# A change to a kernel

A Trainium2 kernel in raw Bass. Each change is traced through the code before it is run; then its result is given, and at the end why.

## The inputs

From the reference program:

~~~python
D_MODEL = 1024
BATCH = 1
SEQ = 256
DEPTH = 2
CHUNK = 64
Q_BLOCK = 128
NORM_EPS = 1e-6
N_MIXERS = 2
N_GDN_LAYERS = (DEPTH + 1) // 2
N_MLA_LAYERS = DEPTH // 2
GDN_K_HEADS = D_MODEL // 128
GDN_V_HEADS = 2 * GDN_K_HEADS
GDN_HEAD_K = 128
GDN_HEAD_V = 128
GDN_CONV = 4
GDN_KEY_DIM = GDN_K_HEADS * GDN_HEAD_K
GDN_VAL_DIM = GDN_V_HEADS * GDN_HEAD_V
GDN_CONV_DIM = 2 * GDN_KEY_DIM + GDN_VAL_DIM
GDN_IN_DIM = GDN_CONV_DIM + GDN_VAL_DIM + 2 * GDN_V_HEADS
MLA_HEADS = D_MODEL // 128
MLA_Q_RANK = 3 * D_MODEL // 8
MLA_KV_RANK = D_MODEL // 4
MLA_NOPE = 128
MLA_ROPE = 64
MLA_V = 128
MLA_IN_DIM = MLA_Q_RANK + MLA_KV_RANK + MLA_ROPE
ROPE_BASE = 10000.0
D_FF = -(-8 * D_MODEL // (3 * 256)) * 256
N_MIXERS_2 = 4
HEAD_DIM = 64
GW = D_MODEL // N_MIXERS_2
HG = GW // HEAD_DIM
CG = GW // HG
DQ = HEAD_DIM // 2
RW_DECAY_RANK = 32
RW_A_RANK = 32
RW_GATE_RANK = 64
RW_GN_EPS = 64e-5
SG_CHUNK = 128
D_FF_2 = 2816
FFN_CONV = 3
ROPE_THETA = 10000.0
EPS = 1e-6
def setup_inputs(seed=0):
    out = dict(first_inputs(seed))
    for name, value in second_inputs(seed + 1).items():
        if name != "x":
            out[name + "_2"] = value
    return out
def setup_inputs(seed=0):
    import zlib
    import numpy as np
    out = dict(_drawn_inputs(seed))
    spreads = {}
    factors = {'norm_ffn': 2.951,
     'gdn_out_norm': 4.093,
     'mla_q_norm': 8.0,
     'mla_kv_norm': 8.0,
     'final_norm': 2.727,
     'norm1_g_2': 2.977,
     'norm2_g_2': 2.784,
     'rw_w_up_2': 3.499,
     'rw_a0_2': 8.0,
     'rw_k_k_2': 64.0,
     'rw_k_a_2': 7.242,
     'rw_ln_g_2': 39.442,
     'rw_ln_b_2': 64.0,
     'df_lam_q1_2': 8.0,
     'df_lam_k1_2': 8.0,
     'df_lam_q2_2': 8.0,
     'df_lam_k2_2': 8.0,
     'df_q_g_2': 8.0,
     'df_k_g_2': 8.0,
     'df_sub_g_2': 31.332,
     'sg_b_2': 7.246,
     'sg_ln_g_2': 8.0,
     'sg_ln_b_2': 39.668,
     'fx_q_g_2': 8.0,
     'fx_k_g_2': 8.0,
     'fx_f_b_2': 19.24,
     'ffn_conv_b_2': 7.267}
    for name, (base, spread) in spreads.items():
        noise = np.random.default_rng([zlib.crc32(name.encode()), seed]).standard_normal(out[name].shape)
        drawn = base * np.exp(spread * noise) if base else spread * noise
        out[name] = __import__('jax').numpy.asarray(drawn.astype(out[name].dtype))
    for name, factor in factors.items():
        out[name] = (out[name] * factor).astype(out[name].dtype)
    return out
~~~

## The kernel

This version passes the check below. Parts that the changes do not touch are left out, as marked.

~~~python
import math
from contextlib import ExitStack
import numpy as np
import concourse.bass as bass
from concourse import mybir
F32 = mybir.dt.float32
I32 = mybir.dt.int32
F32R = mybir.dt.float32r
OP = mybir.AluOpType
ACT = mybir.ActivationFunctionType
AX = mybir.AxisListType
D = 1024
DFF = 2816
NF = DFF // 128
EPS = 1e-6
SLOTW = 2048
NSLOT = 6
UNIT = 1024
NUNIT = 4
NR = 2 * NF * 256
def _cols(w, lists):
    a = np.concatenate([w[:, lo:hi] for lo, hi in lists], axis=1)
    k, n = a.shape
    return a.reshape(k // 128, 128, n).transpose(1, 0, 2).reshape(128, -1)
def _rows(w, k0, k1):
    n = w.shape[1]
    return w[128 * k0:128 * k1].reshape(k1 - k0, 128, n).transpose(1, 0, 2).reshape(128, -1)
BASE = 2048
def stream_plan():
    P = []
    def colblocks(key, get, kt, blocks):
        for i, lists in enumerate(blocks):
            n = sum(h - l for l, h in lists)
            P.append(((key, i), kt * n, lambda I, get=get, lists=lists: _cols(get(I), lists)))
    def rowblocks(key, get, kt):
        for i in range(0, kt, 2):
            j = min(kt, i + 2)
            P.append(((key, i // 2), (j - i) * 1024, lambda I, get=get, i=i, j=j: _rows(get(I), i, j)))
    def ffn(key, up, down):
        colblocks(key + "u", up, 8, [[(o_ + 256 * i, o_ + 256 * i + 256)] for i in range(NF // 2) for o_ in (0, DFF)])
        rowblocks(key + "d", down, NF)
    g = lambda I: I["gdn_w_in"][0]
    colblocks("ba", g, 8, [[(6144, 6176)]])
    colblocks("qk", g, 8, [[(256 * i, 256 * i + 256)] for i in range(8)])
    colblocks("v", g, 8, [[(256 * i, 256 * i + 256)] for i in range(8, 16)])
    colblocks("z", g, 8, [[(256 * i, 256 * i + 256)] for i in range(16, 24)])
    rowblocks("go", lambda I: I["gdn_w_out"][0], 16)
    ffn("f0", lambda I: I["ffn_w_gate_up"][0], lambda I: I["ffn_w_down"][0])
    colblocks("mi", lambda I: I["mla_w_in"][0], 8, [[(0, 512)], [(512, 704)]])
    colblocks("mq", lambda I: I["mla_w_q_up"][0], 3, [[(192 * h, 192 * h + 128) for h in range(4)],
                                                     [(192 * h, 192 * h + 128) for h in range(4, 8)],
                                                     [(192 * h + 128, 192 * h + 192) for h in range(8)]])
    colblocks("mk", lambda I: I["mla_w_kv_up"][0], 2, [[(256 * h, 256 * h + 128) for h in range(8)]])
    colblocks("mv", lambda I: I["mla_w_kv_up"][0], 2, [[(256 * h + 128, 256 * h + 256) for h in range(4 * n, 4 * n + 4)]
                                                      for n in range(2)])
    rowblocks("mo", lambda I: I["mla_w_out"][0], 8)
    ffn("f1", lambda I: I["ffn_w_gate_up"][1], lambda I: I["ffn_w_down"][1])
    for l in range(2):
        colblocks(f"ada{l}", lambda I, l=l: I["ada_w_2"][l], 8, [[(512 * i, 512 * i + 512)] for i in range(12)])
        P.append(((f"misc{l}", 0), 768, lambda I, l=l: np.concatenate([
            np.concatenate([I["rw_w_up_2"][l], I["rw_a_up_2"][l], I["rw_g_up_2"][l]], axis=0),
            I["sg_w_2"][l].transpose(1, 0, 2).reshape(128, 512)], axis=1)))
        colblocks(f"win{l}", lambda I, l=l: I["w_in_2"][l], 8,
                  [[(256 * i, min(896, 256 * i + 256))] for i in range(4)] + [[(896 + 512 * i, min(2948, 1408 + 512 * i))] for i in range(5)])
        rowblocks(f"wo{l}", lambda I, l=l: I["w_out_2"][l], 8)
        ffn(f"g{l}", lambda I, l=l: I["ffn_up_2"][l], lambda I, l=l: I["ffn_down_2"][l])
    return P
def col_plan():
    c = lambda f: (lambda I: f(I).reshape(-1, 128).T)
    P = []
    for l in range(2):
        P += [(("nmix", l), 8, c(lambda I, l=l: I["norm_mix"][l])), (("nffn", l), 8, c(lambda I, l=l: I["norm_ffn"][l]))]
    P += [("conv", 128, c(lambda I: I["gdn_conv_w"][0])), ("gon", 1, c(lambda I: I["gdn_out_norm"][0])),
          ("mqn", 3, c(lambda I: I["mla_q_norm"][0])), ("mkn", 2, c(lambda I: I["mla_kv_norm"][0])),
          ("cond", 8, c(lambda I: I["c_2"][0]))]
    for l in range(2):
        for k, n, name in [("n1", 8, "norm1_g_2"), ("n2", 8, "norm2_g_2"), ("mu", 7, "rw_mu_2"), ("w0", 2, "rw_w0_2"),
                           ("a0", 2, "rw_a0_2"), ("kk", 2, "rw_k_k_2"), ("ka", 2, "rw_k_a_2"), ("rk", 2, "rw_r_k_2"),
                           ("fcw", 132, "ffn_conv_2"), ("fcb", 44, "ffn_conv_b_2")]:
            P.append(((k, l), n, c(lambda I, name=name, l=l: I[name][l])))
        P.append((("adab", l), 48, c(lambda I, l=l: I["ada_b_2"][l])))
        P.append((("sgb", l), 4, lambda I, l=l: I["sg_b_2"][l].T))
    return P
def row_plan():
    P = [("alog", 16, lambda I: I["gdn_a_log"][0]), ("dtb", 16, lambda I: I["gdn_dt_bias"][0]),
         ("fin", 1024, lambda I: I["final_norm"])]
    for l in range(2):
        for k, n, name in [("lng", 256, "rw_ln_g_2"), ("lnb", 256, "rw_ln_b_2"), ("lq1", 32, "df_lam_q1_2"),
                           ("lk1", 32, "df_lam_k1_2"), ("lq2", 32, "df_lam_q2_2"), ("lk2", 32, "df_lam_k2_2"),
                           ("dqg", 32, "df_q_g_2"), ("dkg", 32, "df_k_g_2"), ("dsg", 64, "df_sub_g_2"),
                           ("slg", 256, "sg_ln_g_2"), ("slb", 256, "sg_ln_b_2"), ("fqg", 64, "fx_q_g_2"),
                           ("fkg", 64, "fx_k_g_2"), ("ffb", 4, "fx_f_b_2")]:
            P.append(((k, l), n, lambda I, name=name, l=l: I[name][l]))
    return P
def constants():
    i = np.arange(128)[:, None]
    j = np.arange(128)[None, :]
    f = lambda m: m.astype(np.float32)
    same = i // 64 == j // 64
    C = {"ident": f(i == j), "ones": f(i >= 0) * f(j >= 0), "bd": f(same), "incU": f(same & (i <= j)),
         "strL": f(same & (j < i)), "strU": f(same & (i < j)), "tril": f(j <= i),
         "last": f(i == 64 * (j // 64) + 63)}
    for l in range(6):
        b = 2 ** l
        m = (i // (2 * b) == j // (2 * b)) & ((i // b) % 2 == 1) & ((j // b) % 2 == 0)
        if l == 0:
            C["M0"] = f(m)
        C[f"MT{l}"] = f(m.T)
    C["causal"] = f(j > i) * np.float32(-1e30)
    C["chunk"] = f(j // 64 > i // 64) * np.float32(-1e30)
    C["q4"] = f(i // 32 == np.arange(4)[None, :])
    C["h2"] = f(i // 64 == np.arange(2)[None, :])
    inv = 1.0 / (np.float32(10000.0) ** (np.arange(0, 32, 2, dtype=np.float32) / np.float32(32)))
    ang = np.arange(256, dtype=np.float32)[:, None] * inv.astype(np.float32)[None, :]
    for nm, fn in (("cosB", np.cos), ("sinB", np.sin)):
        C[nm] = fn(ang.astype(np.float64)).astype(np.float32).reshape(2, 128, 16).transpose(1, 0, 2).reshape(128, 32)
    freq = np.float32(10000.0) ** (-np.arange(0, 64, 2, dtype=np.float32) / np.float32(64))
    C["freq"] = np.broadcast_to(freq.astype(np.float32), (128, 32)).copy()
    return C
CONST_ORDER = ["ident", "ones", "bd", "incU", "strL", "strU", "tril", "last", "M0"] + [f"MT{l}" for l in range(6)] + \
              ["causal", "chunk", "q4", "h2", "cosB", "sinB", "freq"]
CONST_W = {**{k: 128 for k in CONST_ORDER}, "q4": 4, "h2": 2, "cosB": 32, "sinB": 32, "freq": 32}
MARKS = []
NAMES = []
PEC = [0]
class Engine:
    def __init__(self, sem):
        self.sem, self.n, self.seen, self.q = sem, 0, {}, []
        self.chained = True
    def op(self, fn, *after, chain=None, inc=True):
        waits = []
        need = {}
        for t in _flat(after):
            if t[1] > need.get(id(t[0]), (None, 0))[1]:
                need[id(t[0])] = t
        if chain is None:
            chain = self.chained
        if chain and self.n:
            need[id(self.sem)] = (self.sem, max(self.n, need.get(id(self.sem), (None, 0))[1]))
        for k, t in need.items():
            if self.seen.get(k, 0) < t[1]:
                self.seen[k] = t[1]
                waits.append(t)
        self.q.append((waits, fn, self.sem if inc else None))
        if inc:
            self.n += 1
            return (self.sem, self.n)
        return (self.sem, self.n + 1)
    @property
    def now(self):
        return (self.sem, self.n)
    def play(self, eng):
        for waits, fn, sem in self.q:
            for s, v in waits:
                eng.wait_ge(s, v)
            ins = fn(eng)
            if sem is not None:
                ins.then_inc(sem, 1)
def _flat(x):
    for t in x:
        if t is None:
            continue
        if not (len(t) == 2 and isinstance(t[1], int)):
            yield from _flat(t)
        elif t[1] > 0:
            yield t
class Slot:
    def __init__(self, ap, sem=None):
        self.ap, self.sem, self.uses, self.ready = ap, sem, 0, None
        self._free, self.held = None, False
    @property
    def free(self):
        return self._free
    @free.setter
    def free(self, tokens):
        self._free, self.held = tokens, False
class Turns:
    def __init__(self, slots):
        self.slots, self.i = slots, 0
    def __call__(self):
        for _ in self.slots:
            s = self.slots[self.i % len(self.slots)]
            self.i += 1
            if not s.held:
                s.held = True
                return s
        raise RuntimeError("every slot is held")
def weave(gens, width):
    gens = list(gens)
    active = []
    while gens or active:
        while gens and len(active) < width:
            active.append(gens.pop(0))
        for g in list(active):
            try:
                next(g)
            except StopIteration:
                active.remove(g)
            yield
def run_all(gen):
    for _ in gen:
        pass
def build_program(nc, A, out, STOP=99):
    ctx = ExitStack()
    with ctx:
        sb = lambda name, n, dt=F32: ctx.enter_context(nc.sbuf_tensor(name, [128, n], dt))
        nsem = [0]
        def sem(name):
            return ctx.enter_context(nc.semaphore(name))
        x = sb("x_sb", 2048)
        x3 = x[:, :].rearrange("p (t n) -> p t n", t=2)
        hTh, hTl = (sb(n, 2048, F32R)[:, :].rearrange("p (k n) -> p k n", k=8) for n in ("hTh", "hTl"))
        cw = sum(CONST_W.values())
        cst = sb("cst", cw)
        C = {}
        o = 0
        for k in CONST_ORDER:
            C[k] = cst[:, o:o + CONST_W[k]]
            o += CONST_W[k]
        ncol = sum(n for _, n, _ in col_plan())
        colt = sb("colt", ncol)
        COL = {}
        o = 0
        for k, n, _ in col_plan():
            COL[k] = colt[:, o:o + n]
            o += n
        LROW = 1412
        rowt = sb("rowt", LROW)
        ROW = {}
        o = 0
        for k, n, _ in row_plan():
            if k in (("lng", 0), ("lng", 1)):
                o = 0
            ROW[k] = rowt[:, o:o + n]
            o += n
        assert o == LROW
        ring = [sb(f"ring{i}", SLOTW) for i in range(NSLOT)]
        wh = [sb(f"wh{i}", UNIT, F32R) for i in range(NUNIT)]
        wl = [sb(f"wl{i}", UNIT, F32R) for i in range(NUNIT)]
        posi = sb("posi", 2, I32)
        small = sb("small", 656)
        modc = sb("modc", 96)
        used = 2048 + 4096 + cw + ncol + LROW + NSLOT * SLOTW + 2 * NUNIT * UNIT + 2 + 656 + 96
        NAR = (229344 - BASE) // 4 - used - 8
        with nc.sbuf_tensor("arena", [128, NAR], F32) as arena:
            pass
        with nc.sbuf_tensor("arena_head", [128, NAR - NR], F32):
            with nc.sbuf_tensor("acts", [128, NR], F32R) as acts:
                pass
        class Arena:
            def __init__(self, at=0):
                self.at = at
            def __call__(self, n):
                a = arena[:, self.at:self.at + n]
                self.at += n
                assert self.at <= NAR, (self.at, NAR)
                return a
        class Pieces:
            def __init__(self, *aps):
                self.aps = [[ap, 0] for ap in aps]
            def __call__(self, n):
                for p in self.aps:
                    if p[1] + n <= p[0].shape[1]:
                        p[1] += n
                        return p[0][:, p[1] - n:p[1]]
                raise RuntimeError(f"no room for {n}: {[(p[0].shape[1], p[1]) for p in self.aps]}")
        psum = [ctx.enter_context(nc.psum_tensor(f"ps{i}", [128, 512], F32)) for i in range(8)]
        bank = Turns([Slot(p[:, :]) for p in psum])
        T, S, V, G = (Engine(sem(f"s_{n}0")) for n in ("pe", "act", "dve", "pool"))
        Q = Engine(None)
        slots = Turns([Slot(ring[i][:, :], sem(f"s_ring{i}")) for i in range(NSLOT)])
        s_par = sem("s_par")
        s_out = sem("s_out")
        s_row = sem("s_row")
        phase_no = [0]
        def barrier():
            phase_no[0] += 1
            MARKS.append(PEC[0])
            import sys as _s
            NAMES.append(_s._getframe(1).f_code.co_name+':'+str(_s._getframe(1).f_lineno))
            toks = [e.now for e in (T, S, V, G)]
            for e, nm in ((T, "pe"), (S, "act"), (V, "dve"), (G, "pool")):
                for s, v in toks:
                    if v and e.seen.get(id(s), 0) < v:
                        e.seen[id(s)] = v
                        e.q.append(([(s, v)], None, None))
            return toks
        def play(E, eng):
            for waits, fn, sm in E.q:
                for s, v in waits:
                    eng.wait_ge(s, v)
                if fn is None:
                    continue
                ins = fn(eng)
                if sm is not None:
                    ins.then_inc(sm, 1)
        def dma(dst, src, s, v):
            Q.q.append(([], lambda e: e.dma_start(dst, src).then_inc(s, v), None))
        dma(x3, A["x"].rearrange("(t p) n -> p t n", p=128), s_par, 16)
        dma(colt[:, :], A["colp"], s_par, 16)
        dma(cst[:, :], A["cst"], s_par, 16)
        dma(rowt[:, 0:1056], A["rowp"][:, 0:1056].to_broadcast([128, 1056]), s_par, 16)
        dma(posi[:, :], A["posi"], s_par, 16)
        PAR = (s_par, 80)
        plan = stream_plan()
        offs = {}
        o = 0
        for key, width, _ in plan:
            offs[key] = (o, width)
            o += 128 * width
        taken = []
        def weights(key, part=0):
            if part == 0:
                taken.append(key)
            off, width = offs[key]
            s = slots()
            s.uses += 1
            src = A["ws"][off:off + 128 * width].rearrange("(p n) -> p n", p=128)[:, SLOTW * part:min(width, SLOTW * part + SLOTW)]
            width = src.shape[1]
            waits = list(_flat([s.free]))
            Q.q.append((waits, lambda e, s=s, src=src, width=width: e.dma_start(s.ap[:, 0:width], src).then_inc(s.sem, 16), None))
            s.ready = (s.sem, 16 * s.uses)
            return s
        units = Turns([Slot((wh[i], wl[i])) for i in range(NUNIT)])
        lo_turn = [0]
        def halves(hi, lo, src, *after, E=None, EH=None):
            a = cp(hi, src, *after, E=EH or S, chain=False)
            b = tt(lo, src, hi, OP.subtract, a, *after, E=E, chain=False)
            return [a, b]
        def unit(src, free_of=None, pool=0):
            u = units()
            k, n = src.shape[1], src.shape[2]
            hi, lo = (w[:, 0:k * n].rearrange("p (k n) -> p k n", k=k) for w in u.ap)
            lo_turn[0] += 1
            e = G if pool and lo_turn[0] % pool == 0 else V
            u.ready = halves(hi, lo, src, u.free, free_of.ready, E=e)
            u.hi, u.lo = hi, lo
            return u
        def mm3(o_, lh, ll, rh, rl, *after, start, stop, inc):
            mm(o_, lh, rh, *after, start=start, stop=False, inc=False)
            mm(o_, lh, rl, start=False, stop=False, inc=False)
            return mm(o_, ll, rh, start=False, stop=stop, inc=inc)
        def unchained(on):
            for e in (S, V, G):
                e.chained = not on
        def mm(o_, l, r, *after, start=True, stop=True, inc=None):
            PEC[0] += 2 if l.dtype == F32 else 1
            return T.op(lambda e: e.matmul(o_, l, r, start=start, stop=stop), *after, chain=False,
                        inc=stop if inc is None else inc)
        def tr(o_, i_, *after, inc=True):
            k = i_.shape[0]
            PEC[0] += 1
            return T.op(lambda e: e.transpose(o_, i_, C["ident"][0:k, 0:k]), *after, chain=False, inc=inc)
        def act(o_, i_, f, *after, scale=1.0, bias=0.0, accum=None, chain=None):
            return S.op(lambda e: e.activation(o_, i_, f, bias=bias, scale=scale, accum_out=accum), *after, chain=chain)
        def tt(o_, a, b, op, *after, E=None, chain=None):
            return (E or V).op(lambda e: e.tensor_tensor(o_, a, b, op), *after, chain=chain)
        def ts(o_, a, s1, s2, op0, op1, *after, E=None, chain=None):
            if s2 is None:
                return (E or V).op(lambda e: e.tensor_scalar(o_, a, s1, None, op0), *after, chain=chain)
            return (E or V).op(lambda e: e.tensor_scalar(o_, a, s1, s2, op0, op1), *after, chain=chain)
        def stt(o_, a, s, b, op0, op1, *after, chain=None):
            return V.op(lambda e: e.scalar_tensor_tensor(out=o_, in0=a, scalar=s, in1=b, op0=op0, op1=op1), *after, chain=chain)
        def cp(o_, a, *after, E=None, chain=None):
            E = E or V
            if E is S:
                return act(o_, a, ACT.Copy, *after, chain=chain)
            return E.op(lambda e: e.tensor_copy(o_, a), *after, chain=chain)
        def rec(o_, a, *after, chain=None):
            return V.op(lambda e: e.reciprocal(o_, a), *after, chain=chain)
        def red(o_, a, op, *after, chain=None):
            return V.op(lambda e: e.tensor_reduce(o_, a, AX.X, op), *after, chain=chain)
        def zero(o_, *after, E=None, v=0.0):
            return (E or G).op(lambda e: e.memset(o_, v), *after)
        def bc(ap, shape):
            return ap.to_broadcast(shape)
        def rsqrt(buf, *after):
            a = act(buf, buf, ACT.Sqrt, *after)
            return rec(buf, buf, a)
        def v4(ap):
            return ap.rearrange("p (h n) -> p h n", h=4)
# ... lines 382 to 421 left out
        def free_bank():
            while all(s_.held for s_ in bank.slots):
                yield
            return bank()
        def main_bank():
            while all(s_.held for s_ in bank.slots):
                tick()
            return bank()
        def tick():
            for g in list(live):
                try:
                    next(g)
                except StopIteration:
                    live.remove(g)
            if hooks:
                try:
                    next(hooks[0])
                except StopIteration:
                    hooks.pop(0)
        def flush():
            while live or hooks:
                tick()
# ... lines 444 to 523 left out
        def residual(t, n, ps, tok):
            v = x3[:, t, 512 * n:512 * n + 512]
            return tt(v, v, ps, OP.add, tok, chain=False)
# ... lines 527 to 559 left out
        def gdn():
# ... lines 561 to 573 left out
            def cb_ba(t, ps, tok):
                bad.append(cp(ba[:, t, :], ps, tok))
                return bad[-1]
# ... lines 577 to 622 left out
            def cb_qk(f, c, b, tok):
                d = yield from conv(f, c, b, tok, qk[:, f:f + c, :], None)
                kq_tok.append(d)
# ... lines 626 to 643 left out
            def cb_z(f, c, b, tok):
                b.free = act(zT[:, f:f + c, :], b.ap.rearrange("p (j n) -> p j n", j=2), ACT.Silu, tok)
                zdone.append(b.free)
                yield
# ... lines 648 to 709 left out
            def buffers(take, last):
                f4 = lambda: [v4(take(512)) for _ in range(2)]
                B = {n: f4() for n in ("d", "e", "A", "AT", "X", "XT", "Q", "G", "kd", "VN")}
                B["H"] = v4(last(512))
                B["zero"] = [zero(B["VN"][i], E=G) for i in range(2)]
                B["prev"] = None
                return B
            spot = [0]
            def in_ring(n):
                i, o_ = divmod(spot[0], SLOTW)
                spot[0] += n
                return ring[i][:, o_:o_ + n]
            al3 = Arena(base)
            BS = [buffers(al3, in_ring), buffers(in_ring, in_ring)]
            def heads4(sg, B):
# ... lines 725 to 788 left out
                for c in range(4):
                    t, hf = c // 2, c % 2
                    ps_ = slice(64 * hf, 64 * hf + 64)
                    cc = slice(64 * hf, 64 * hf + 64)
                    b1 = yield from free_bank()
                    for h in range(4):
                        a = mm(v4(b1.ap)[:, h, :], Bd[t][:, h, :], H[:, h, :], tH, tw[t], b1.free)
                    yield
                    tv = b1.free = tt(VN[hf][ps_], BAT[t][ps_], v4(b1.ap)[ps_], OP.subtract, a, tu[t], vfree[hf])
                    if hf == 0:
                        bo = yield from free_bank()
                    yield
                    if c < 3:
                        b2 = yield from free_bank()
                        for h in range(4):
                            a2 = mm(v4(b2.ap)[:, h, :], Bkd[t][:, h, :], VN[hf][:, h, :], tkd[t], tv, b2.free)
                    for h in range(4):
                        mm(v4(bo.ap)[:, h, cc], H[:, h, :], BG[t][:, h, cc], tqd[t], tH, bo.free, start=True, stop=False, inc=False)
                        a3 = mm(v4(bo.ap)[:, h, cc], VN[hf][:, h, :], BQ[t][:, h, cc], tQ[t], tv, start=False)
                    vfree[hf] = a3
                    yield
                    if c < 3:
                        for h in range(4):
                            tH = stt(H[:, h, :], H[:, h, :], egl[:, c, h:h + 1], v4(b2.ap)[:, h, :], OP.mult, OP.add, a2, a3, eg)
                        b2.free = tH
                    if hf == 1:
                        bo.free = cp(oT[:, hs, 128 * t:128 * t + 128], v4(bo.ap), a3, tu, E=S)
                    yield
                B["prev"] = [e.now for e in (T, S, V, G)]
            unchained(True)
            def pair(i):
                yield from heads4(i, BS[i])
                yield from heads4(i + 2, BS[i])
# ... lines 822 to 850 left out
            def gate_out():
                for f in range(0, 16, 2):
                    b = bank()
                    for j in range(2):
                        a2 = mm(b.ap[:, 256 * j:256 * j + 256], bc(C["ident"][0:16, f + j:f + j + 1], [16, 128]), rT[0:16, :],
                                a, b.free)
                    zz = zT[:, f:f + 2, :]
                    d = tt(zz, zz, oT[:, f:f + 2, :], OP.mult, ga, gb_, E=G)
                    b.free = d = tt(zz, zz, b.ap.rearrange("p (j n) -> p j n", j=2), OP.mult, a2, d)
                    yield halves(oh[:, f:f + 2, :], ol[:, f:f + 2, :], zz, d)
            go_ = gate_out()
            tk_ = {}
            def oh_tok(k):
                if k not in tk_:
                    tk_[k] = tk_[k + 1] = next(go_)
                return tk_[k]
# ... lines 867 to 871 left out
        HH = [acts[:, i * NF * 256:(i + 1) * NF * 256].rearrange("p (f n) -> p f n", f=NF) for i in range(2)]
# ... lines 873 to 881 left out
            def load(i):
                w = ada_slots[i % 3]
                off = offs[(f"ada{l}", i // 2)][0]
                src = A["ws"][off:off + 128 * 4096].rearrange("(p n) -> p n", p=128)[:, 2048 * (i % 2):2048 * (i % 2) + 2048]
                waits = list(_flat([w.free]))
                w.uses += 1
                Q.q.append((waits, lambda e, s=w, src=src: e.dma_start(s.ap, src).then_inc(s.sem, 16), None))
                w.ready = (w.sem, 16 * w.uses)
                if i % 2 == 0:
                    taken.append((f"ada{l}", i // 2))
# ... lines 892 to 935 left out
            def cb(i, c, b, tok):
                if i % 4 == 0:
                    s_ = st["s"] = sg()
                    s_.ready = b.free = act(s_.ap, b.ap, ACT.Silu, tok, s_.free)
                    return
                s_ = st["s"]
                f = 2 * (i // 4)
                d = b.free = tt(s_.ap, s_.ap, b.ap, OP.mult, tok, s_.ready)
                yield
                s3 = s_.ap.rearrange("p (j n) -> p j n", j=2)
                s_.free = halves(HH[0][:, f:f + 2, :], HH[1][:, f:f + 2, :], s3, d, E=G)
                dn.append(s_.free)
# ... lines 948 to 955 left out
        def rope_pairs(dst, src, cos, sin, tmp, x1, x2, y1, y2, *after):
            a = tt(y1, x1, cos, OP.mult, *after)
            a = tt(tmp, x2, sin, OP.mult, a)
            a = tt(y1, y1, tmp, OP.subtract, a)
            a = tt(y2, x1, sin, OP.mult, a)
            a = tt(tmp, x2, cos, OP.mult, a)
            return tt(y2, y2, tmp, OP.add, a)
        def softmax(s_sb, scale, tok, sl):
            mx = sl[:, 0:1]
            a = red(mx, s_sb, OP.max, tok)
            a = ts(mx, mx, -scale, None, OP.mult, None, a)
            yield
            a = act(s_sb, s_sb, ACT.Exp, a, scale=scale, bias=mx, accum=sl[:, 1:2])
            yield
            return rec(sl[:, 1:2], sl[:, 1:2], a)
# ... lines 971 to 977 left out
                def cb_mi(t, ps, tok, c0=c0, cn=cn):
                    done.append(cp(pj[:, t, c0:c0 + cn], ps, tok))
                    return done[-1]
# ... lines 981 to 1046 left out
            def cbq(i, c, b, tok):
                b.free = cp(qn[:, i:i + c, :], b.ap.rearrange("p (j n) -> p j n", j=2), tok, E=S)
                qd.append(b.free)
                yield
# ... lines 1051 to 1053 left out
            def cb_qr(t, ps, tok):
                xr = ps.rearrange("p (h n two) -> p h n two", h=8, two=2)
                yr = qr[:, t, :].rearrange("p (h n two) -> p h n two", h=8, two=2)
                cb_ = bc(cosM[:, t, :].unsqueeze(1), [128, 8, 32])
                sb_ = bc(sinM[:, t, :].unsqueeze(1), [128, 8, 32])
                tm = tmp[:, 0:256].rearrange("p (h n) -> p h n", h=8)
                qrd.append(rope_pairs(None, None, cb_, sb_, tm, xr[:, :, :, 0], xr[:, :, :, 1], yr[:, :, :, 0], yr[:, :, :, 1],
                                      tok, trig))
                return qrd[-1]
# ... lines 1063 to 1071 left out
            def cbk(i, c, b, tok):
                b.free = cp(kn[:, i:i + c, :], b.ap.rearrange("p (j n) -> p j n", j=2), tok, E=S)
                qd.append(b.free)
                yield
# ... lines 1076 to 1079 left out
                def cbv(t, ps, tok, n=n):
                    qd.append(cp(vt[:, t, 512 * n:512 * n + 512], ps, tok))
                    return qd[-1]
# ... lines 1083 to 1133 left out
        def final_norm():
            al = Arena()
            junk = al(1024)
            st = small[:, 0:2]
            for i in range(2):
                a = act(junk, x3[:, i, :], ACT.Square, accum=st[:, i:i + 1])
            a = ts(st, st, 1.0 / D, EPS, OP.mult, OP.add, a)
            a = rsqrt(st, a)
            for i in range(2):
                a = stt(x3[:, i, :], x3[:, i, :], st[:, i:i + 1], ROW["fin"], OP.mult, OP.mult, a)
            barrier()
            layer_rows(0)
        def layer_rows(l):
            ends_ = [e.now for e in (T, S, V, G)]
            c0 = 1056 + LROW * l
            Q.q.append((ends_, lambda e: e.dma_start(rowt[:, :], A["rowp"][:, c0:c0 + LROW].to_broadcast([128, LROW]))
                        .then_inc(s_row, 16), None))
        def layer2(l):
            R = lambda k: ROW[(k, l)]
            K = lambda k: COL[(k, l)]
# ... lines 1154 to 1160 left out
            def gate_row(gate, c0):
                for n in range(2):
                    b = bank()
                    for k in range(4):
                        a2 = mm(b.ap[:, 128 * k:128 * k + 128], bc(mc[:, c0 + 4 * n + k:c0 + 4 * n + k + 1], [128, 128]), C["ident"],
                                b.free)
                    b.free = cp(gate[:, 512 * n:512 * n + 512], b.ap, a2, E=S)
                return b.free
# ... lines 1169 to 1189 left out
            def cb(i, c, b, tok):
                p3 = b.ap.rearrange("p (j n) -> p j n", j=2)
                a = [ts(pa[:, i + j, :], p3[:, j, :], mu1[:, i + j:i + j + 1], None, OP.mult, None, tok, tmu) for j in range(c)]
                a = [stt(pa[:, i + j, 1:256], p3[:, j, 0:255], K("mu")[:, i + j:i + j + 1], pa[:, i + j, 1:256],
                         OP.mult, OP.add, a[j]) for j in range(c)]
                b.free = a
                pad.extend(a)
                yield
# ... lines 1198 to 1212 left out
                def cbp(t, ps, tok, blk=blk, cn=cn):
                    ptd.append(cp(pt[:, t, 512 * blk:512 * blk + cn], ps, tok, E=S if t else V))
                    return ptd[-1]
# ... lines 1216 to 1245 left out
            def gated(t, n, ps, tok):
                s_ = gb()
                v = x3[:, t, 512 * n:512 * n + 512]
                a = tt(s_.ap, ps, gate[:, 512 * n:512 * n + 512], OP.mult, tok, s_.free)
                s_.free = tt(v, v, s_.ap, OP.add, a)
                return a
# ... lines 1252 to 1358 left out
        def diff_attention(l, R, K, lam_init, pt, yt, al, pre):
# ... lines 1360 to 1392 left out
            for h in range(8):
                tk = ts(kp[:, h, :], kT[:, h // 4, :], C["q4"][:, h % 4:h % 4 + 1], None, OP.mult, None, ds, E=G)
            sc = float(32) ** -0.5
            sbf = Turns([Slot(al(512)) for _ in range(3)])
# ... lines 1397 to 1399 left out
            def head(q, h):
# ... lines 1401 to 1404 left out
                for j in range(2):
                    m = 2 * h + j
                    a = mm(b.ap[:, 256 * j:256 * j + n], qT[:, m // 4, qs], kp[:, m, 0:n], ds, tk, b.free)
                yield
                s3 = ss.ap.rearrange("p (j n) -> p j n", j=2)
# ... lines 1410 to 1451 left out
        def forgetting(l, R, K, pt, yt, al, pre):
# ... lines 1453 to 1463 left out
            FT = small[:, 400:656]
# ... lines 1465 to 1477 left out
            FR = junk.rearrange("p t n -> p (t n)").rearrange("p (h n) -> p h n", h=4)
# ... lines 1479 to 1496 left out
            for h in range(4):
                tk = ts(kp[:, h, :], kT[:, h // 2, :], C["h2"][:, h % 2:h % 2 + 1], None, OP.mult, None, ds, E=G)
            sc = float(64) ** -0.5
            MARKS.append(PEC[0]); NAMES.append('fx heads start')
            stt_ = Turns([Slot(small[:, 240 + 4 * i:244 + 4 * i]) for i in range(4)])
            ptb = Turns([Slot(al(256)) for _ in range(3)])
            def head(q, h):
# ... lines 1504 to 1506 left out
                b = yield from free_bank()
                a = mm(b.ap[:, 0:n], qT[:, h // 2, qs], kp[:, h, 0:n], ds, tk, b.free)
                yield
                a2 = stt(ss.ap[:, 0:n], b.ap[:, 0:n], sc, FR[:, h, 0:n], OP.mult, OP.subtract, a, z9, ss.free, st_.free)
# ... lines 1511 to 1531 left out
                yield
                b.free = cp(yt[:, q, 768 + 64 * h:832 + 64 * h], b.ap[:, 0:64], a)
            yield from weave([head(q, h) for q in range(2) for h in range(4)], 3)
        def rwkv(l, R, K, misc, pa, yt, al, pre):
            f2 = lambda: al(512).rearrange("p (g n) -> p g n", g=2)
            flat = lambda ap: ap.rearrange("p h n -> p (h n)")
            two = lambda ap: flat(ap).rearrange("p (t n) -> p t n", t=2)
            r, k, v, lo = pa[:, 0:2, :], pa[:, 2:4, :], pa[:, 4:6, :], pa[:, 6, :]
            a0 = act(lo[0:32, :], lo[0:32, :], ACT.Tanh, pre)
            a1 = act(lo[64:128, :], lo[64:128, :], ACT.Sigmoid, pre)
            lw, aa, gg = f2(), f2(), al(512).rearrange("p (t n) -> p t n", t=2)
            kk, kf, sq, rs_ = f2(), f2(), f2(), al(512)
            for g in range(2):
                a = ts(kk[:, g, :], k[:, g, :], K("kk")[:, g:g + 1], None, OP.mult, None, pre)
            a = tt(sq, kk, kk, OP.mult, a)
            yield
            b = yield from free_bank()
            tn = mm(b.ap, C["bd"], sq, a, b.free)
            b1 = yield from free_bank()
            for g in range(2):
                w1 = mm(b1.ap[:, 256 * g:256 * g + 256], misc[0:32, 128 * g:128 * g + 128], lo[0:32, :], a0, pre, b1.free)
            yield
            tn = b.free = ts(rs_, b.ap, 1e-24, None, OP.max, None, tn)
            for g in range(2):
                e1 = b1.free = act(lw[:, g, :], b1.ap[:, 256 * g:256 * g + 256], ACT.Sigmoid, w1, bias=K("w0")[:, g:g + 1])
            b2 = yield from free_bank()
            for g in range(2):
                w2 = mm(b2.ap[:, 256 * g:256 * g + 256], misc[32:64, 128 * g:128 * g + 128], lo[32:64, :], pre, b2.free)
            yield
            tn = act(rs_, rs_, ACT.Sqrt, tn)
            s1 = ts(lw, lw, -math.exp(-0.5), None, OP.mult, None, e1)
            for g in range(2):
                e2 = b2.free = act(aa[:, g, :], b2.ap[:, 256 * g:256 * g + 256], ACT.Sigmoid, w2, bias=K("a0")[:, g:g + 1])
            b3 = yield from free_bank()
            for t in range(2):
                w3 = mm(b3.ap[:, 256 * t:256 * t + 256], lo[64:128, 128 * t:128 * t + 128], misc[64:128, 0:256], a1, pre, b3.free)
            yield
            tn = rec(rs_, rs_, tn)
            lc = f2()
            for g in range(2):
                for c in range(4):
                    s2 = V.op(lambda e, g=g, c=c: e.tensor_tensor_scan(lc[:, g, 64 * c:64 * c + 64], C["ones"][:, 0:64],
                                                                       lw[:, g, 64 * c:64 * c + 64], 0.0, OP.mult, OP.add), s1)
            yield
            tkk = tt(kk, kk, rs_.rearrange("p (g n) -> p g n", g=2), OP.mult, tn)
            e3 = b3.free = cp(gg, b3.ap.rearrange("p (t n) -> p t n", t=2), w3, E=S)
            el, en = f2(), f2()
            t1 = act(el, lc, ACT.Exp, s2)
            t2 = act(en, lc, ACT.Exp, s2, scale=-1.0)
            t3 = tt(lw, lc, lw, OP.subtract, s2)
            t3 = act(lw, lw, ACT.Exp, t3)
            yield
            tkf = []
            for g in range(2):
                a = ts(kf[:, g, :], aa[:, g, :], 1.0, K("ka")[:, g:g + 1], OP.subtract, OP.mult, e2)
                tkf.append(stt(kf[:, g, :], kf[:, g, :], 1.0, k[:, g, :], OP.add, OP.mult, a, pre))
            bb = aa
            tbb = tt(bb, kk, aa, OP.mult, tkf, tkk)
            rk = sq
            for g in range(2):
                trk = stt(rk[:, g, :], r[:, g, :], K("rk")[:, g:g + 1], kf[:, g, :], OP.mult, OP.mult, tkf, tkk)
            yield
            b = yield from free_bank()
            for g in range(2):
                for t in range(2):
                    a2 = mm(b.ap[:, 4 * t + 2 * g:4 * t + 2 * g + 2], rk[:, g, 128 * t:128 * t + 128], C["h2"], trk, b.free)
            pc = small[:, 296:304].rearrange("p (c g) -> p c g", c=4)
            tpc = cp(pc, el[:, :, 63:256:64].rearrange("p g c -> p c g"), t1)
            tr_ = tt(r, r, el, OP.mult, t1, trk)
            tkt = tt(kf, kf, en, OP.mult, t2, trk)
            yield
            bon = small[:, 288:296].rearrange("p (t n) -> p t n", t=2)
            tbon = b.free = cp(bon, b.ap[:, 0:8].rearrange("p (t n) -> p t n", t=2), a2)
            tbt = tt(bb, bb, en, OP.mult, tbb)
            tat = tt(kk, kk, lw, OP.mult, t3, tbb)
            alld = [tr_, tkt, tbt, tat]
            yield
            pads = {}
            for nm, src in (("b", bb), ("k", kf)):
                for hf in range(2):
                    dst = f2()
                    for g in range(2):
                        tpad = ts(dst[:, g, :], src[:, g, :], C["h2"][:, hf:hf + 1], None, OP.mult, None, tbt, tkt, E=G)
                    pads[(nm, hf)] = dst
            vk, kt_, bt_, at2 = el, en, sq, lw
            tk = []
            for src, dst in ((v, vk), (kf, kt_), (bb, bt_), (kk, at2)):
                b = yield from free_bank()
                for g in range(2):
                    for t in range(2):
                        a = tr(b.ap[:, 256 * t + 128 * g:256 * t + 128 * g + 128], src[:, g, 128 * t:128 * t + 128], alld, pre, b.free)
                yield
                b.free = cp(two(dst), b.ap.rearrange("p (t n) -> p t n", t=2), a, alld, tbon, tpc, E=S)
                tk.append(b.free)
            vk, kt_, bt_, at2 = two(vk), two(kt_), two(bt_), two(at2)
            f4 = lambda: [v4(al(512)) for _ in range(2)]
            BA, BAT, BP, BY, BAk, BRb = (f4() for _ in range(6))
            BRk = [v4(rs_), v4(flat(lc))]
            pm = [v4(flat(pads[(nm, hf)])) for nm in "bk" for hf in range(2)]
            BX, BXT = pm[0:2], pm[2:4]
            tA, tAT, tAk, tRb, tRk = ([None] * 2 for _ in range(5))
            msk = lambda m: bc(C[m].unsqueeze(1), [128, 4, 128])
            for dst, lst, nm, other, mask, swap in ((BA, tA, "b", kk, "strL", False), (BAk, tAk, "k", kk, "strU", True),
                                                    (BRb, tRb, "b", r, "incU", True), (BRk, tRk, "k", r, "incU", True)):
                for t in range(2):
                    cs = slice(128 * t, 128 * t + 128)
                    b = yield from free_bank()
                    for h in range(4):
                        p_, o_ = pads[(nm, h % 2)][:, h // 2, cs], other[:, h // 2, cs]
                        lastp = mm(v4(b.ap)[:, h, :], p_ if swap else o_, o_ if swap else p_, alld, tpad, b.free)
                    yield
                    lst[t] = b.free = tt(dst[t], v4(b.ap), msk(mask), OP.mult, lastp)
                    if dst is BA:
                        b = yield from free_bank()
                        for h in range(4):
                            a = tr(v4(b.ap)[:, h, :], BA[t][:, h, :], tA[t], b.free)
                        tAT[t] = b.free = cp(BAT[t], v4(b.ap), a, E=S)
            txt = [None] * 2
            def inverse(t):
                txt[t] = yield from invert(BA[t], BAT[t], BX[t], BXT[t], BP[t], BY[t], [tA[t], lastp], tAT[t])
            MARKS.append(PEC[0]); NAMES.append('rw inverse start')
            yield from weave([inverse(0), inverse(1)], 2)
            MARKS.append(PEC[0]); NAMES.append('rw inverse end')
            uu, wT, av = two(BA[0]), flat(BP[0]).rearrange("p (g n) -> p g n", g=2), two(BX[0])
            H = flat(BAT[0])[:, 0:256].rearrange("p (g n) -> p g n", g=2)
            tmpH = flat(BAT[0])[:, 256:512].rearrange("p (g n) -> p g n", g=2)
            SA = [flat(BAT[1])[:, 256 * i:256 * i + 256].rearrange("p (g n) -> p g n", g=2) for i in range(2)]
            z = two(BP[1])
            tH = zero(H, txt, E=V)
            tz = [zero(SA[i], txt, E=G) for i in range(2)] + [zero(z, txt, E=G)]
            b = yield from free_bank()
            for t in range(2):
                for h in range(4):
                    a = mm(b.ap[:, 256 * t + 64 * h:256 * t + 64 * h + 64], BAk[t][:, h, :], vk[:, t, 64 * h:64 * h + 64], tk, tAk, b.free)
            yield
            tav = b.free = cp(av, b.ap.rearrange("p (t n) -> p t n", t=2), a, txt)
            tw = []
            for g in range(2):
                b = yield from free_bank()
                for t in range(2):
                    for hf in range(2):
                        a = mm(b.ap[:, 256 * t + 128 * hf:256 * t + 128 * hf + 128], at2[:, t, 128 * g:128 * g + 128],
                               BXT[t][:, 2 * g + hf, :], tk, txt, b.free)
                yield
                b4 = b.ap.rearrange("p (t j n) -> p t j n", t=2, j=2)
                for hf in range(2):
                    ps_ = slice(64 * hf, 64 * hf + 64)
                    b.free = cp(wT[ps_, g, :].rearrange("p (t n) -> p t n", t=2), b4[ps_, :, hf, :], a, txt, E=S)
                tw.append(b.free)
            b = yield from free_bank()
            for t in range(2):
                for h in range(4):
                    a2 = mm(b.ap[:, 256 * t + 64 * h:256 * t + 64 * h + 64], BXT[t][:, h, :], av[:, t, 64 * h:64 * h + 64], tav, txt, b.free)
            yield
            tu = b.free = cp(uu, b.ap.rearrange("p (t n) -> p t n", t=2), a2, txt)
            yb = two(BX[1])
            af, ay, ty = [None] * 2, [None] * 2, []
            for c in range(4):
                t, hf = c // 2, c % 2
                ps_ = slice(64 * hf, 64 * hf + 64)
                b1 = yield from free_bank()
                for g in range(2):
                    a = mm(b1.ap[:, 128 * g:128 * g + 128], wT[:, g, 128 * t:128 * t + 128], H[:, g, :], tH, tw, b1.free)
                vz = z[:, hf, :]
                if c < 3:
                    zz = cp(vz[ps_], vk[ps_, t, :], tz, tk, af[hf], E=G)
                yield
                s1 = b1.free = stt(flat(SA[hf])[ps_], uu[ps_, t, :], -1.0, b1.ap[ps_, 0:256], OP.mult, OP.subtract,
                                   a, tu, tz, af[hf], ay[hf])
                yield
                if c < 3:
                    b2 = yield from free_bank()
                    for g in range(2):
                        mm(b2.ap[:, 128 * g:128 * g + 128], bt_[:, t, 128 * g:128 * g + 128], SA[hf][:, g, :], s1, tk, b2.free,
                           start=True, stop=False, inc=False)
                        af[hf] = mm(b2.ap[:, 128 * g:128 * g + 128], kt_[:, t, 128 * g:128 * g + 128], vz[:, 128 * g:128 * g + 128], zz,
                                    start=False)
                by = yield from free_bank()
                for g in range(2):
                    mm(by.ap[:, 128 * g:128 * g + 128], r[:, g, 128 * t:128 * t + 128], H[:, g, :], tH, by.free,
                       start=g == 0, stop=False, inc=False)
                for h in range(4):
                    mm(by.ap[:, 64 * h:64 * h + 64], BRb[t][:, h, :], SA[hf][:, h // 2, 64 * (h % 2):64 * (h % 2) + 64], s1, tRb,
                       start=False, stop=False, inc=False)
                    a = mm(by.ap[:, 64 * h:64 * h + 64], BRk[t][:, h, :], vk[:, t, 64 * h:64 * h + 64], tRk, tk,
                           start=False, stop=h == 3, inc=h == 3)
                ay[hf] = a
                yield
                if c < 3:
                    th = tt(tmpH, H, b2.ap[:, 0:256].rearrange("p (g n) -> p g n", g=2), OP.add, af[hf], tH, txt)
                    b2.free = th
                    for g in range(2):
                        tH = stt(H[:, g, :], tmpH[:, g, :], pc[:, c, g:g + 1], C["bd"], OP.mult, OP.mult, th, tpc, a)
                by.free = cp(yb[ps_, t, :], by.ap[ps_, 0:256], a, txt, E=S)
                ty.append(by.free)
                yield
            MARKS.append(PEC[0]); NAMES.append('rw chunks end')
            y4 = yb.rearrange("p t (h w) -> p t h w", w=64)
            st = small[:, 272:288].rearrange("p (j t n) -> p j t n", j=2, t=2)
            jk = two(BA[1]).rearrange("p t (h w) -> p t h w", h=4)
            a = red(st[:, 0], y4, OP.add, ty)
            a = ts(st[:, 0], st[:, 0], 1.0 / 64, None, OP.mult, None, a)
            yield
            for t in range(2):
                a2 = tt(y4[:, t], y4[:, t], bc(st[:, 0, t, :].unsqueeze(2), [128, 4, 64]), OP.subtract, a)
            yield
            a = tt(jk, y4, y4, OP.mult, a2, txt)
            a = red(st[:, 1], jk, OP.add, a)
            a = ts(st[:, 1], st[:, 1], 1.0 / 64, 64e-5, OP.mult, OP.add, a)
            yield
            a = act(st[:, 1], st[:, 1], ACT.Sqrt, a)
            yield
            a = rec(st[:, 1], st[:, 1], a)
            for t in range(2):
                a2 = tt(y4[:, t], y4[:, t], bc(st[:, 1, t, :].unsqueeze(2), [128, 4, 64]), OP.mult, a)
            yield
            a = tt(yb, yb, bc(R("lng").unsqueeze(1), [128, 2, 256]), OP.mult, a2)
            a = tt(yb, yb, bc(R("lnb").unsqueeze(1), [128, 2, 256]), OP.add, a)
            yield
            for t in range(2):
                a2 = tt(jk[:, t], vk[:, t, :].rearrange("p (h w) -> p h w", w=64), bc(bon[:, t, :].unsqueeze(2), [128, 4, 64]),
                        OP.mult, a, tbon, tk)
            yield
            a = tt(yb, yb, jk.rearrange("p t h w -> p t (h w)"), OP.add, a2)
            MARKS.append(PEC[0]); NAMES.append('rw end')
            tt(yt[:, :, 0:256], yb, gg, OP.mult, a, e3)
        def run():
            for e in (T, S, V, G):
                e.q.append(([PAR], None, None))
            stages = [gdn, lambda: ffn1(0), mla, lambda: ffn1(1), final_norm, lambda: layer2(0), lambda: layer2(1)]
            for i, st in enumerate(stages):
                if i >= STOP:
                    break
                st()
                if STOP in (50, 60) and i == 5:
                    break
        run()
        assert sorted(map(str, taken)) == sorted(str(k) for k, _, _ in plan) or STOP != 99
        ends = [e.now for e in (T, S, V, G)]
        Q.q.append(([t for t in ends if t[1]],
                    lambda e: e.dma_start(out.rearrange("(t p) n -> p t n", p=128), x3).then_inc(s_out, 16), None))
        Q.q.append(([(s_out, 16)], None, None))
        block = ctx.enter_context(nc.Block())
        @block.sync
        def _(eng):
            play(Q, eng)
        @block.gpsimd
        def _(eng):
            play(G, eng)
        @block.scalar
        def _(eng):
            play(S, eng)
        @block.vector
        def _(eng):
            play(V, eng)
        @block.tensor
        def _(eng):
            play(T, eng)
def kernel(**inputs):
    import concourse.bacc as _bacc
    from concourse.bass_utils import run_bass_kernel_spmd as _run
    I = {k: np.asarray(v) for k, v in inputs.items()}
    arrays = {
        "x": np.ascontiguousarray(I["x"][0]),
        "ws": np.concatenate([np.ascontiguousarray(fn(I)).reshape(-1) for _, _, fn in stream_plan()]),
        "colp": np.ascontiguousarray(np.concatenate([fn(I) for _, _, fn in col_plan()], axis=1)),
        "rowp": np.ascontiguousarray(np.concatenate([fn(I).reshape(-1) for _, _, fn in row_plan()]).reshape(1, -1)),
        "posi": np.ascontiguousarray(I["positions"].reshape(2, 128).T),
    }
    cs = constants()
    arrays["cst"] = np.ascontiguousarray(np.concatenate([cs[k] for k in CONST_ORDER], axis=1))
    nc = _bacc.Bacc("TRN2", target_bir_lowering=False, num_devices=1, dynamic_dma_scratch_size=1024)
    A = {k: nc.dram_tensor(f"in_{k}", a.shape, mybir.dt.from_np(a.dtype), kind="ExternalInput").ap() for k, a in arrays.items()}
    out = nc.dram_tensor("out_0", (256, 1024), F32, kind="ExternalOutput").ap()
    build_program(nc, A, out)
    r = _run(nc, [{f"in_{k}": a for k, a in arrays.items()}], core_ids=[0])
    return r.results[0]["out_0"].reshape(1, 256, 1024)
~~~

## The check

Each version is built for the chip and then run in the instruction-level simulator with its race detector on. The run must end, and the outputs must be finite and agree with the reference within bounds. A version can fail by a data race, a semaphore race, a deadlock, NaN or inf, wrong values, a read of memory that it has not written, or a refusal by the build. The simulator fills memory that was never written with NaN and refuses most reads of bytes that still belong to an earlier tile.

## Change 1, to the kernel above

~~~diff
--- before.py
+++ after.py
@@ -196,7 +196,7 @@
                 next(g)
             except StopIteration:
                 active.remove(g)
-            yield
+        yield
 def run_all(gen):
     for _ in gen:
         pass
@@ -1694,7 +1694,7 @@
                     a = mm(b1.ap[:, 128 * g:128 * g + 128], wT[:, g, 128 * t:128 * t + 128], H[:, g, :], tH, tw, b1.free)
                 vz = z[:, hf, :]
                 if c < 3:
-                    zz = cp(vz[ps_], vk[ps_, t, :], tz, tk, af[hf], E=G)
+                    zz = cp(vz[ps_], vk[ps_, t, :], tz, tk, af[hf], E=S)
                 yield
                 s1 = b1.free = stt(flat(SA[hf])[ps_], uu[ps_, t, :], -1.0, b1.ap[ps_, 0:256], OP.mult, OP.subtract,
                                    a, tu, tz, af[hf], ay[hf])
~~~

### Trace

1. The diff has two hunks.
   - Hunk 1, `weave`: the `yield` moves from inside `for g in list(active)` to after it. The generator now yields once per round, not once per member step. It touches the order in which instructions are emitted, and through `free_bank` the PSUM bank turns.
   - Hunk 2, `rwkv`, chunk loop: `zz = cp(vz[ps_], vk[ps_, t, :], tz, tk, af[hf], E=G)` becomes `E=S`. It touches z (in BP[1]), vk (in el), the count of s_act0, and the count of s_pool0.

2. Hunk 1, termination. Take two members of three steps each, width 2. Before, every `next` was followed by a yield. Now round 1 advances both and yields, as do rounds 2 and 3; round 4 meets StopIteration twice, removes both and yields, and `while gens or active` ends. With eight heads and width 3, a removed head is replaced at the top of the next round, as before. The order among members of one weave is unchanged unless a member spins in `free_bank` or itself runs a weave.

3. Is an ordering lost when other generators interleave differently? `Engine.op` turns every token into a wait unless `seen` already holds that value. `seen` is updated in emission order, which is the queue's own order, so a skipped wait stands earlier in the same queue. Tokens name instructions already emitted, apart from `inc=False`, which promises n+1; those are followed at once, with no yield between, by an incrementing matmul: in `rwkv`, `af[hf] = mm(...)` and the h==3 matmul. A new interleaving therefore forms no wait on something later.

4. Can the build spin for ever on banks? `free_bank` yields while all eight are held, so a livelock needs every holder to be waiting for another bank. In the `rwkv` chunk loop b1 is released by s1 before b2 is taken, so it asks for `by` holding only b2. Its `by.free` comes with no further acquisition. In `heads4`, bo is held while b2 is asked for; the two pairs hold two banks between them when both ask. The visible part of `forgetting` takes one bank, then steps. The middles of `head` in both attentions and of `invert` are left out, so their holdings cannot be counted; nothing printed reaches eight with all waiting.

5. Can `bank()` called directly raise "every slot is held"? `gate_out` and `gate_row` do so. The states seen by an outer caller between yields are now round ends. The lines that call them around a weave are left out; `gate_out` itself releases each bank before yielding. No printed line shows a direct call beside live holders.

6. Hunk 2, legality. `cp` with E is S becomes `activation(o_, a, ACT.Copy, bias=0.0, scale=1.0)`. Both operands are fp32 in SBUF, 64 partitions from 0 or 64, 256 wide. Copy is in every table set, as the Trainium skill's ScalarE page states, so no wrong table is met.

7. Hunk 2, reads of vk. `tk` carries the S tokens of the four transposed copies; vk is the first. The wait is explicit, so activation pipelining on one engine does not matter. Later writers of vk in the loop: none.

8. Hunk 2, writes to vz.
   - c=0, hf=0: `af[0]` is None. `tz` holds the three Pool memsets, including z, so S waits for them; formerly Pool did. Copy into z[0:64, 0, :].
   - c=1, hf=1: z[64:128, 1, :], same waits.
   - c=2, hf=0: `af[0]` is the PE token of the last matmul reading z[:, 0, :] at c=0, so the overwrite is ordered.
   - c=3: no copy, no b2.

   The reader `mm(..., vz[...], zz, start=False)` waits on the S token. Its other 64 rows come from the Pool memset: Pool to S by `tz`, S to PE by `zz`, a complete chain.

9. Did any reader lean on the Pool queue for SA zeros? SA is read after `s1`, and s1 on V waits `tz`. The `by` matmuls also name s1. So removing the Pool copy removes no needed edge.

10. Neighbours on S: the S copy may stall behind `af[hf]`, a PE token emitted two chunks earlier. PE does not need a later S instruction to complete that, so no cycle forms. The pb accumulation start flags are unchanged: b2 has one start per 128-column group, each finished before the next.

11. Weighing: the riskiest new access is the ScalarE write of z[0:64, 0, :] at c=2, closed by `af[hf]`; the first write is closed by `tz`. Hunk 1 changes pacing only, with residual risk in unprinted bank holders. The forecast is that the version passes.

Verdict before the run: it passes the check (chance of passing: 90 in 100).

### Result

The version passed the check.

## Why change 1 passed

A near version failed with a data race:

~~~text
RaceCondition: Serialization hazard (Pool instruction with Q7 core 4 reading SBUF partitions 64-79 then Pool instruction with Q7 core 0 reading SBUF partitions 64-79): the earlier instruction is Pool instruction #170 and engine Pool is only synchronized with Pool instructions through #166 when the current instruction issues; two Q7 cores both reading, or both writing, the same 16 SBUF partitions at the same time can corrupt data and hang the Pool engine (seen on trn2 hardware). Make the Pool engine wait for the earlier instruction's completion before it issues the current one.
Earlier instruction:
[cut]
~~~

From that version to this one:

~~~diff
--- before.py
+++ after.py
@@ -1695,5 +1695,5 @@
                 vz = z[:, hf, :]
                 if c < 3:
-                    zz = cp(vz[ps_], vk[ps_, t, :], tz, tk, af[hf], E=G)
+                    zz = cp(vz[ps_], vk[ps_, t, :], tz, tk, af[hf], E=S)
                 yield
                 s1 = b1.free = stt(flat(SA[hf])[ps_], uu[ps_, t, :], -1.0, b1.ap[ps_, 0:256], OP.mult, OP.subtract,
~~~

The easiest place to break is the Pool queue. With `E=G`, the copy of `vk[ps_, t, :]` starts at partition 64 when `hf` is 1, so Q7 core 0 reads partitions 64-79, as the message counts cores. A Pool instruction over all 128 partitions reads those rows with core 4. The rule in the message: Pool must wait for the earlier instruction before issuing the second. The Trainium skill's GPSIMD page likewise says that consecutive Pool instructions are no barrier between cores.

The copy's waits are `tz, tk, af[hf]`. They cover the memsets, but not a Pool read that another generator emits between the memsets and the copy. The near version keeps the new `yield` place in `weave`, and Pool was synchronized only through #166 when the copy, which comes after #170, issued. #170 is likely a full-height multiply such as `kp[:, h, :]` in an attention generator; the message is cut and does not name it.

With `E=S` the chunk copy leaves Pool, so that half-height read is gone. Data stays ordered: `tz` and `tk` before the write, `af[hf]` before reuse at c=2, `zz` before the matmul. The kernel before the change held the same Pool copy; no printed wait protected it against such a read, so likely only the old emission order did. The pass settles nothing about the chip.

The trace in hindsight. The forecast was right. Step 8 decided it for data: `tz`, `tk`, `af[hf]` and `zz` order every access to z on the new engine, and step 9 shows that SA needs no edge from the removed copy. Step 10 writes "pb accumulation" where the bank is `b2`.

The gap is the Pool hazard. No step asked which Q7 core reads partitions 64-79 when an operand starts at 64, or which Pool neighbours the new pacing brings near. Step 11's "Hunk 1 changes pacing only" leaves out that pacing alone, with `E=G` kept, races.

Steps 4 and 5 rested partly on left-out bank holders in `invert`, both `head` functions and the callers; the pass settles those doubts for this build.

To carry over. When a change alters how generators interleave on an unchained Pool queue, check each Pool operand that starts at a partition other than 0 against nearby full-height Pool operands, and find the wait between them. Moving such a copy to another engine removes its side of the hazard if its data waits are kept.
